# A change to a kernel

A Trainium2 kernel in raw Bass. Each change is traced through the code before it is run; then its result is given, and at the end why.

## The inputs

From the reference program:

~~~python
D_MODEL = 1024
BATCH = 1
SEQ = 1024
DEPTH = 2
N_MIXERS = 2
N_GDN_LAYERS = (DEPTH + N_MIXERS - 1) // N_MIXERS
N_GLA_LAYERS = DEPTH // N_MIXERS
CHUNK = 64
CONV_K = 4
GDN_HEADS = 8
GDN_DK = 128
GDN_DV = 256
GDN_KEY = GDN_HEADS * GDN_DK
GDN_VAL = GDN_HEADS * GDN_DV
GDN_QKV = 2 * GDN_KEY + GDN_VAL
GDN_IN = GDN_QKV + GDN_VAL + 2 * GDN_HEADS
GLA_HEADS = 4
GLA_DK = 128
GLA_DV = 256
GLA_KEY = GLA_HEADS * GLA_DK
GLA_VAL = GLA_HEADS * GLA_DV
GLA_RANK = 16
GLA_GATE_NORM = 16.0
GLA_IN = 2 * GLA_KEY + 2 * GLA_VAL + GLA_RANK
DEEP_ALPHA = (2.0 * DEPTH) ** 0.25
DEEP_BETA = (8.0 * DEPTH) ** -0.25
LN_EPS = 1e-5
RMS_EPS = 1e-6
L2_EPS = 1e-6
DEPTH_2 = 1
N_META = 16
BLOCK = 128
PAD = BLOCK - N_META
WINDOW = 128
A_HEADS = 8
A_KV_HEADS = 2
A_HEAD_DIM = 64
B_HEADS = 8
B_HEAD_DIM = 64
B_Q_RANK = 256
B_KV_RANK = 128
IDX_HEADS = 4
IDX_DIM = 64
TOPK_MAX = 256
N_BUCKETS = 32
MAX_DISTANCE = 128
TOTAL_HEADS = A_HEADS + B_HEADS
EPS = 1e-6
NEG = -1e30
def setup_inputs(seed=0):
    out = dict(first_inputs(seed))
    for name, value in second_inputs(seed + 1).items():
        if name != "x":
            out[name + "_2"] = value
    return out
def setup_inputs(seed=0):
    import zlib
    import numpy as np
    out = dict(_drawn_inputs(seed))
    spreads = {}
    factors = {'gdn_norm_w': 8.0,
     'gla_b_gk': 4.798,
     'gla_norm_w': 8.0,
     'attn_norm_g_2': 3.48,
     'b_gates_2': 8.0,
     'q_norm_g_2': 8.0,
     'kv_norm_g_2': 7.266,
     'idx_k_ln_g_2': 6.475,
     'idx_k_ln_b_2': 8.0,
     'sinks_2': 64.0,
     'rel_bias_2': 2.988,
     'ffn_norm_g_2': 6.584}
    for name, (base, spread) in spreads.items():
        noise = np.random.default_rng([zlib.crc32(name.encode()), seed]).standard_normal(out[name].shape)
        drawn = base * np.exp(spread * noise) if base else spread * noise
        out[name] = jnp.asarray(drawn.astype(out[name].dtype))
    for name, factor in factors.items():
        out[name] = (out[name] * factor).astype(out[name].dtype)
    return out
~~~

## The kernel

This version passes the check below. Parts that the changes do not touch are left out, as marked.

~~~python
import math
from contextlib import ExitStack
import numpy as np
import concourse.bass as bass
from concourse import mybir
F32 = mybir.dt.float32
I32 = mybir.dt.int32
ALU = mybir.AluOpType
ACT = mybir.ActivationFunctionType
AX = mybir.AxisListType
T = 1024
D = 1024
# ... lines 13 to 22 left out
NSLOT = 4
# ... lines 24 to 37 left out
class Queue:
    def __init__(self, sem):
        self.sem, self.ops, self.n, self.seen, self.pending = sem, [], 0, {}, []
    def do(self, fn, after=(), inc=True):
# ... lines 42 to 56 left out
        self.ops.append((waits, fn, inc))
        return (self.sem, self.n)
    def last(self):
        if not self.n:
            return None
        assert self.ops[-1][2]
        return (self.sem, self.n)
def program(nc, I, out, stop_after=None):
    ctx = ExitStack()
    with ctx:
# ... lines 67 to 69 left out
        def sem(name):
            s = ctx.enter_context(nc.semaphore(name))
            sem_names.append(s)
            return len(sem_names) - 1
        PE, AC, DV, PL, SP = (Queue(sem(f"s_{n}")) for n in ("pe", "act", "dve", "pool", "sp"))
        engines = [PE, AC, DV, PL]
        def mm(o, l, r, start, stop, after=(), inc=False):
            return PE.do(lambda e: e.matmul(o, l, r, start=start, stop=stop), after, inc)
        def tr(o, i, ident, after=(), inc=False):
            return PE.do(lambda e: e.transpose(o, i, ident), after, inc)
        def act(o, i, f, after=(), bias=0.0, scale=1.0, acc=None):
            if acc is None:
                return AC.do(lambda e: e.activation(o, i, f, bias=bias, scale=scale), after)
            return AC.do(lambda e: e.activation(o, i, f, bias=bias, scale=scale, accum_out=acc), after)
        def ts(o, i, s1, s2, o0, o1=None, after=(), q=None):
            if o1 is None:
                return (q or DV).do(lambda e: e.tensor_scalar(o, i, s1, None, o0), after)
            return (q or DV).do(lambda e: e.tensor_scalar(o, i, s1, s2, o0, o1), after)
        def stt(o, i0, s, i1, o0, o1, after=()):
            return DV.do(lambda e: e.scalar_tensor_tensor(o, i0, s, i1, o0, o1), after)
        def tt(o, i0, i1, op, after=(), q=None):
            return (q or DV).do(lambda e: e.tensor_tensor(o, i0, i1, op), after)
        def cp(o, i, after=()):
            return DV.do(lambda e: e.tensor_copy(o, i), after)
        def red(o, i, op, after=()):
            return DV.do(lambda e: e.tensor_reduce(o, i, AX.X, op), after)
        def recip(o, i, after=()):
            return DV.do(lambda e: e.reciprocal(o, i), after)
        def mset(o, v, after=(), q=None):
            return (q or PL).do(lambda e: e.memset(o, v), after)
        def asel(o, i, pattern, base, mult, op, fill, after=()):
            return PL.do(lambda e: e.affine_select(out=o, in_=i, compare_op=op, fill=fill, base=base,
                                                   pattern=pattern, channel_multiplier=mult), after)
        dma_sems = {}
        def dma(o, i, key, after=(), q=None):
            if key not in dma_sems:
                dma_sems[key] = [sem(f"d_{key}"), 0]
            s = dma_sems[key]
            prev = (s[0], s[1]) if s[1] else None
            s[1] += 16
# ... lines 110 to 115 stand in the diff
                q.pending.append(all_)
            return all_
        y = sb("y", [128, NT, D])
        slots = [sb(f"w{i}", [128, 4096]) for i in range(NSLOT)]
        xT = sb("xT", [128, 8, T])
        consts = sb("consts", [128, 5 * 128])
        ident, U, ones, U16 = (consts[:, i * 128:(i + 1) * 128] for i in range(4))
# ... lines 123 to 126 left out
        def take(n):
            a = top[0]
            top[0] += n
            assert top[0] <= AR, top[0]
            return arena[:, a:a + n]
# ... lines 132 to 134 left out
        class Banks:
            def __init__(self, ids, pair=False):
                self.ids, self.at, self.pair = ids, 0, pair
            def get(self):
                i = self.ids[self.at % len(self.ids)]
                self.at += 1
                both = [2 * i, 2 * i + 1] if self.pair else [i]
                w = []
                for b in both:
                    assert freed[b] != "held", b
                    w.append(freed[b])
                    freed[b] = "held"
                return (PP[i] if self.pair else bank[i]), w, both
        def give(both, t):
            for b in both:
                freed[b] = t
# ... lines 151 to 154 left out
        def load_next(slot, after):
            i = state["next"]
            if i >= len(plan):
                return
            state["next"] += 1
            n = plan[i][2]
            slab_slot[i] = slot
            slab_ticket[i] = dma(slots[slot][:, 0:n], I["wall"][i, :, 0:n], f"w{slot}", after)
        used = [0]
        def slab(name, idx):
            i = used[0]
            used[0] += 1
            assert plan[i][:2] == (name, idx), (plan[i], name, idx)
            s = slab_slot[i]
# ... lines 169 to 177 stand in the diff
            a = cursor[0]
# ... lines 179 to 185 stand in the diff
        tU = asel(U, U, [[1, 128]], 0, -1, ALU.is_ge, 0.0, t0)
        t0 = mset(U16, 1.0 / 16.0)
        tU16 = asel(U16, U16, [[1, 128]], 0, -1, ALU.is_ge, 0.0, t0)
        tones = mset(ones, 1.0)
        tcm = mset(cm05, -0.5)
        tmask = dma(masks[:, 0:7, :], I["masks"], "masks")
        tconst = [tid, tU, tU16, tones, tcm, tmask]
        def row(o, name, n):
            return dma(o, I[name].partition_broadcast(128), name)
        def col(o, name):
            return dma(o, I[name], name)
        def rsqrt(o, i, after=()):
            n = i.shape[-1]
            return tt(o, i, cm05[0:i.shape[0], 0:n], ALU.pow, [after, tcm], q=PL)
        def interleave(gens):
            live = list(gens)
            while live:
                for g in list(live):
                    for _ in range(g[1]):
                        try:
                            next(g[0])
                        except StopIteration:
                            live.remove(g)
                            break
# ... lines 210 to 216 stand in the diff
                tp = tr(b[:, t * 128:(t + 1) * 128], og[:, t * 128:(t + 1) * 128], ident, [w, t_og, tid], t == 3)
            yield
            t_oT = tt(oT.rearrange("p (j t c) -> p j t c", j=2, t=2), b.rearrange("p (j t c) -> p j t c", j=2, t=2),
                      nwc.unsqueeze(1).unsqueeze(3).to_broadcast([128, 2, 2, 128]), ALU.mult,
                      [tp, t_nw, st.get("oT_read")])
            give(h, t_oT)
            yield
            for hf in range(2):
                b, w, h = ring.get()
                for t in range(4):
                    tp = mm(b, oT[:, t * 128:(t + 1) * 128], wo[:, t * 1024 + hf * 512:t * 1024 + hf * 512 + 512],
# ... lines 228 to 230 left out
                if first:
                    st["y"][n] = stt(yv, yv, ALPHA, b, ALU.mult, ALU.add, [tp, st["y"][n]])
                else:
                    st["y"][n] = tt(yv, yv, b, ALU.add, [tp, st["y"][n]])
                give(h, st["y"][n])
            st["oT_read"] = tp
            fin.append(tp)
        def gate_tile(n, wg, t_wg, gs, ring, fin, gs_free):
            b, w, h = ring.get()
            for k in range(8):
                tp = mm(b, xT[:, k, n * 128:(n + 1) * 128], wg[:, k * 512:(k + 1) * 512], k == 0, k == 7,
                        [w, st["xT"][n], t_wg], k == 7)
                yield
            fin.append(tp)
            t_th = act(gs, b, ACT.Tanh, [tp, gs_free], scale=0.5)
            t_gs = stt(gs, gs, 1.0, b, ALU.add, ALU.mult, t_th)
            st[("gs", n)] = t_gs
            give(h, t_gs)
            st[("gate_mm", n)] = tp
        def gated_norm(o, t_o, rq, gs, t_gs, scr, scr_free, tiny, key):
# ... lines 251 to 257 left out
            if rq is not None:
                t = tt(f, r, rq, ALU.mult, t)
            else:
                f = r
            for j in range(2):
                c = slice(j * 256, (j + 1) * 256)
                t2 = stt(gs[:, c], o[:, c], f[:, j:j + 1], gs[:, c], ALU.mult, ALU.mult, [t, t_gs, t_o])
            st[key] = t2
            return t2, tss
        def layer_norm_tile(n, g_row, b_row, t_rows, tiny):
# ... lines 268 to 272 left out
            t = ts(r[:, 0:1], mv[:, 1:2], 1e-5, None, ALU.add, None, t)
            t = rsqrt(r[:, 1:2], r[:, 0:1], t)
            t = ts(v, v, mv[:, 0:1], r[:, 1:2], ALU.subtract, ALU.mult, [t, ta])
            st["ln_free"] = t
            t = tt(v, v, g_row, ALU.mult, [t, t_rows])
            st["y"][n] = tt(v, v, b_row, ALU.add, t)
        def to_xT(n, src, t_src, pairs, free, gcol=None):
            b, w, h = pairs.get()
            for k in range(8):
                tp = tr(b[:, k * 128:(k + 1) * 128], src[:, k * 128:(k + 1) * 128], ident, [w, t_src], k == 7)
            o = xT[:, :, n * 128:(n + 1) * 128]
            v = b.rearrange("p (k c) -> p k c", k=8)
            if gcol is None:
                st["xT"][n] = act(o, v, ACT.Copy, [tp, free])
            else:
                st["xT"][n] = tt(o, v, gcol.unsqueeze(2).to_broadcast([128, 8, 128]), ALU.mult, [tp, free])
            give(h, st["xT"][n])
# ... lines 290 to 305 stand in the diff
        nwg = sm(2)
        t_nwg = col(nwg, "gdn_nw")
        wba = Wba = sb("wba", [128, 128])
        t_wba = col(wba[:, :], "w_ba")
        alr, dtr = sm(8), sm(8)
        t_al = row(alr, "gdn_a_log", 8)
        t_dt = row(dtr, "gdn_dt_bias", 8)
        beta, gg, gc, eg, ekd, egl = (sm(64) for _ in range(6))
        tmp = sm(64)
        rqk = sm(32)
# ... lines 316 to 359 stand in the diff
            wv, t_wv, s_v = slab("gdn_v", g)
            pairs = Banks([0, 1], pair=True)
            spare = Banks([6])
            vpair = Banks([2], pair=True)
            acc_free = [group_end, group_end]
            sq_b, sq_w, sq_h = spare.get()
            t_qk = []
            t_v = None
            conv = [(wqk, t_wqk, i) for i in range(4)] + [(wv, t_wv, i) for i in range(4)]
            late = []
# ... lines 370 to 376 stand in the diff
                give(h, t)
                acc_free[a] = tp
                return t
            def finish_q(i, a, acc, t_s):
# ... lines 381 to 395 stand in the diff
                    drop(s_v, tp)
                a = i % 2
                acc = accs[a]
                f = g * 8 + i
                t = act(acc, b, ACT.Copy, [tp, acc_free[a], t_cw], scale=cw[:, f, 3:4])
                for s_ in range(1, 4):
                    t = stt(acc[:, s_:], b[:, 0:T - s_], cw[:, f, 3 - s_:4 - s_], acc[:, s_:], ALU.mult, ALU.add, [t, tp])
                give(h, t)
                if i < 4:
                    t_s = act(qk[:, i, :], acc, ACT.Silu, [t, group_end])
                    t_qk.append(t_s)
                    late.append(lambda i=i, a=a, acc=acc, t_s=t_s: t_qk.append(finish_q(i, a, acc, t_s)))
# ... lines 408 to 415 stand in the diff
            t = tt(rqk, rqk, cm05[:, 0:32], ALU.pow, [t, tcm, group_end], q=PL)
            t = ts(rqk[:, 0:16], rqk[:, 0:16], 128.0 ** -0.5, None, ALU.mult, None, t)
            rq = rqk[:, 0:16].rearrange("p (j n) -> p n j", j=2)
            rk = rqk[:, 16:32].rearrange("p (j n) -> p n j", j=2)
            t_r = t
            h0 = 2 * g
            def two(a):
                return v3(a)[:, :, h0:h0 + 2]
            def pj(a):
                return a.rearrange("p (n j) -> p n j", n=8)
            t = tt(pj(s_A), two(beta), rk, ALU.mult, [t_r, t_dec, group_end])
            t2 = tt(pj(s_kbe), pj(s_A), two(eg), ALU.mult, t)
            t3 = tt(pj(s_kd), two(ekd), rk, ALU.mult, t2)
            t4 = cp(pj(tmp16), rq, t3)
            t_sc = [t, t2, t3, t4, t_r]
# ... lines 431 to 438 stand in the diff
                cs = slice(n * 128, (n + 1) * 128)
                prev = rec.get(("T", n - 1))
                prev2 = rec.get(("R", n - 2))
                tu = [ts(rhsU[:, j * 128:(j + 1) * 128], U, v3(gg)[:, n, h0 + j:h0 + j + 1], None, ALU.mult, None,
                         [t_g, tU, prev], q=PL) for j in range(2)]
                b, w, h = tb.get()
                for j in range(2):
                    tp1 = tr(b[:, j * 128:(j + 1) * 128], qk[:, 2 + j, cs], ident, [w, t_all], j == 1)
                tp = mm(b[:, 256:512], ones, rhsU, True, True, tu, True)
# ... lines 448 to 451 left out
                for j in range(2):
                    c = slice(j * 128, (j + 1) * 128)
                    rr.append(ts(dt_[:, c], b[:, 256 + j * 128:384 + j * 128], v3(gc)[:, n, h0 + j:h0 + j + 1], 0.0,
                                 ALU.subtract, ALU.min, [tp, prev, t_dec]))
                for j in range(2):
                    c = slice(j * 128, (j + 1) * 128)
                    t_kbe.append(ts(kbe[:, c], b[:, c], pj(s_kbe)[:, n, j:j + 1], None, ALU.mult, None, [tp1, prev, t_all]))
                t = act(dt_, dt_, ACT.Exp, rr)
                for j in range(2):
                    c = slice(j * 128, (j + 1) * 128)
                    t_kd.append(act(kd[p][:, c], b[:, c], ACT.Copy, [tp1, prev2, t_all, rr, t_kbe],
                                    scale=pj(s_kd)[:, n, j:j + 1]))
                give(h, [t_kd, rr, t_kbe])
                t_D = asel(dt_.rearrange("p (j c) -> p j c", j=2), dt_.rearrange("p (j c) -> p j c", j=2),
                           [[0, 2], [1, 128]], 0, -1, ALU.is_ge, 0.0, t)
                b, w, h = tb.get()
                for j in range(2):
                    mm(b[:, j * 128:(j + 1) * 128], qk[:, 2 + j, cs], qk[:, 2 + j, cs], True, True, [w, t_all])
# ... lines 470 to 542 left out
            def recur(n, fin):
                p = n % 2
                cs = slice(n * 128, (n + 1) * 128)
                ready = rec[("T", n)]
# ... lines 547 to 571 left out
                if n < 7:
# ... lines 573 to 577 left out
                    if n:
                        t_s = [stt(S[:, j * 256:(j + 1) * 256], S[:, j * 256:(j + 1) * 256],
                                   v3(egl)[:, n, h0 + j:h0 + j + 1], b[:, j * 256:(j + 1) * 256], ALU.mult, ALU.add,
                                   [tp, t_S, rec["S_read"]]) for j in range(2)]
                    else:
                        t_s = [cp(S, b, [tp, group_end])]
                    give(h, t_s)
                    rec["S"] = t_s
                b, w, h = rb.get()
                for j in range(2):
                    e = slice(j * 256, (j + 1) * 256)
                    tp = mm(b[:, e], qkT[p][:, j * 128:(j + 1) * 128], vnew[:, e], True, True, [w, t_vn, ready], j == 1)
                rec["vnew_read"] = tp
                rec[("R", n)] = tp
                yield
                if n:
                    t_o = tt(ob, o1s, b, ALU.add, [tp, t_o1, st.get("ob_read")])
                else:
                    t_o = cp(ob, b, [tp, st.get("ob_read")])
                give(h, t_o)
                t_og, rec["o1_read"] = gated_norm(ob, t_o, pj(tmp16)[:, n, :], gs[p], st[("gs", n)], o1s, t_o,
                                                  (ss_, ms_, r_, f_), "gn_free")
                st["ob_read"] = t_og
                rec[("og", n)] = t_og
            rec["banks"] = Banks([6, 7])
            fin = []
            if g == 0:
                st["oT_read"] = None
            def gate(n):
                return gate_tile(n, wg, t_wg, gs[n % 2], fill_ring, fin, [rec.get(("og_read", n - 2)), group_end])
            def emit_out(n):
                yield from norm_out(n, gs[n % 2], rec[("og", n)], wo, t_wo, nwg, t_nwg, oT, fill_ring, g == 0, fin)
                rec[("og_read", n)] = fin[-1]
            def fill(n):
                if n >= 1:
# ... lines 613 to 623 stand in the diff
                if n == 6:
# ... lines 625 to 631 stand in the diff
        pr = Banks([0, 1, 2, 3], pair=True)
        for n in range(8):
            layer_norm_tile(n, gb[0], gb[1], t_rows, ln_tiny)
            to_xT(n, y[:, n, :], st["y"][n], pr, group_end)
        group_end = barrier()
        def finish(t_out):
            names = list(sem_names)
            block = ctx.enter_context(nc.Block())
            def play(q, e):
                for waits, fn, inc in q.ops:
                    for s, v in waits:
                        e.wait_ge(names[s], v)
                    i = fn(e)
# ... lines 645 to 647 left out
            def _(e):
# ... lines 649 to 652 left out
            def _(e):
                play(PE, e)
            @block.vector
            def _(e):
                play(DV, e)
            @block.scalar
            def _(e):
                play(AC, e)
            @block.gpsimd
            def _(e):
                play(PL, e)
        def dump():
            o3 = out.rearrange("(n p) d -> p n d", p=128)
            return [dma(o3, y[:, :, :], "out", [st["y"], barrier()])]
# ... lines 667 to 670 left out
        gk = take(2048).rearrange("p (n c) -> p n c", n=8)
        lowT = take(1024)
        qk = take(4096).rearrange("p (j t) -> p j t", j=4)
        vtok = take(4096).rearrange("p (n e) -> p n e", n=8)
        bb, kdf = take(256), take(256)
        Fs = [take(256), take(256)]
        qe, kd, AT, eb = ([take(256), take(256)] for _ in range(4))
        ob, S, oT = (take(512) for _ in range(3))
        gs = [take(512), take(512)]
        rows = take(512)
        mi = masks[:, :, :].bitcast(I32)
        t_mi = dma(mi, I["imasks"], "mi", group_end)
        wlow = wba[:, :]
        t_wlow = dma(wlow, I["w_low"], "w_ba", group_end)
        wup = rows[0:17, 0:512]
        t_wup = [dma(rows[0:16, 0:512], I["w_up"], "wup", group_end), dma(rows[16:17, 0:512], I["b_gk"], "bgk", group_end)]
        ss_, ms_, r_, f_ = (sm(2) for _ in range(4))
        nwg = sm(2)
        t_nwg = ts(nwg, nwg, 0.5, None, ALU.mult, None, dma(nwg, I["gla_nw"], "gla_nw", group_end))
        pr = Banks([0], pair=True)
        b, w, h = pr.get()
        t_one = mset(lowT[0:32, :], 1.0, group_end)
        for hf in range(2):
            for k in range(8):
                tp = mm(b[0:16, hf * 512:hf * 512 + 512], wlow[:, k * 16:(k + 1) * 16], xT[:, k, hf * 512:hf * 512 + 512],
                        k == 0, k == 7, [w, t_wlow, st["xT"]], hf == 1 and k == 7)
        t_low = act(lowT[0:16, :], b[0:16, :], ACT.Copy, [tp, t_one])
        give(h, t_low)
        t_z = [mset(AT[0], 0.0, group_end), mset(AT[1], 0.0, group_end)]
        gk_end = barrier()
        group_end = gk_end
        for g in range(2):
# ... lines 703 to 708 stand in the diff
                if i == 3:
# ... lines 710 to 738 stand in the diff
            tb = Banks([2, 3, 4, 5])
            rec = {"banks": Banks([6, 7])}
            h0 = 2 * g
            def t_phase(n):
                p = n % 2
                cs = slice(n * 128, (n + 1) * 128)
                prev = rec.get(("T", n - 1))
                prev2 = rec.get(("R", n - 2))
                b, w, h = tb.get()
                for j in range(2):
                    tp = mm(b[:, j * 128:(j + 1) * 128], gk[:, n, j * 128:(j + 1) * 128], U16, True, True,
                            [w, t_gk, tU16], j == 1)
# ... lines 751 to 754 left out
                t_eb = act(eb[p], bb, ACT.Exp, [t_b, prev2])
                t = [ts(kdf[:, j * 128:(j + 1) * 128], bb[:, j * 128:(j + 1) * 128], bb[:, j * 128 + 127:j * 128 + 128],
                        None, ALU.subtract, None, [t_b, prev]) for j in range(2)]
                t_ek = act(kdf, kdf, ACT.Exp, t, scale=-1.0)
                e3 = kdf.rearrange("p (j c) -> p j c", j=2)
                t_qe = tt(qe[p].rearrange("p (j c) -> p j c", j=2), qk[:, 0:2, cs],
                          eb[p].rearrange("p (j c) -> p j c", j=2), ALU.mult, [t_eb, t_qk, prev2])
                t_kf = tt(kdf.rearrange("p (j c) -> p j c", j=2), qk[:, 2:4, cs], e3, ALU.mult, [t_ek, t_qk, prev])
                yield
                b, w, h = tb.get()
                for j in range(2):
                    tp = tr(b[:, j * 128:(j + 1) * 128], kdf[:, j * 128:(j + 1) * 128], ident, [w, t_kf], j == 1)
# ... lines 767 to 769 left out
                b, w, h = tb.get()
                for j in range(2):
                    tp = mm(b[:, j * 128:(j + 1) * 128], qk[:, 2 + j, cs], qk[:, j, cs], True, True, [w, t_qk], j == 1)
                A3 = AT[p].rearrange("p (j c) -> p j c", j=2)
                def pick(l, b, h, tp, t_at):
                    m = mi[:, l, :].unsqueeze(1).to_broadcast([128, 2, 128])
                    d = b[:, 0:256].rearrange("p (j c) -> p j c", j=2)
                    t = DV.do(lambda e: e.copy_predicated(A3, m, d), [tp, t_at, t_mi, prev2, t_z])
                    give(h, t)
# ... lines 779 to 805 stand in the diff
                rec["F0"], rec["F1"] = t_F
                rec[("T", n)] = [t_at, t_kd, t_qe, t_kf, tp]
            def recur(n, fin):
                p = n % 2
                ready = rec[("T", n)]
                rb = rec["banks"]
                t_S = rec.get("S")
                b, w, h = rb.get()
                for j in range(2):
                    e = slice(j * 256, (j + 1) * 256)
                    c = slice(j * 128, (j + 1) * 128)
                    tp = mm(b[:, e], AT[p][:, c], vtok[:, n, e], True, n == 0, [w, ready, t_vs], n == 0 and j == 1)
                    if n:
                        tp = mm(b[:, e], qe[p][:, c], S[:, e], False, True, t_S, j == 1)
                yield
                t_o = cp(ob, b, [tp, st.get("ob_read"), group_end])
                t_og, t_scr = gated_norm(ob, t_o, None, gs[p], st[("gs", n)], b, t_o, (ss_, ms_, r_, f_), "gn_free")
                give(h, [t_og, t_scr])
                st["ob_read"] = [t_og, t_scr]
                rec[("og", n)] = t_og
                t_sr = tp
                if n < 7:
                    b, w, h = rb.get()
                    for j in range(2):
                        e = slice(j * 256, (j + 1) * 256)
                        tp = mm(b[:, e], kd[p][:, j * 128:(j + 1) * 128], vtok[:, n, e], True, True, [w, ready, t_vs], j == 1)
                    yield
                    if n:
                        t_s = [stt(S[:, j * 256:(j + 1) * 256], S[:, j * 256:(j + 1) * 256],
                                   eb[p][:, j * 128 + 127:j * 128 + 128], b[:, j * 256:(j + 1) * 256], ALU.mult, ALU.add,
                                   [tp, t_S, t_sr]) for j in range(2)]
                    else:
                        t_s = [cp(S, b, [tp, group_end])]
                    give(h, t_s)
                    rec["S"] = t_s
                    rec[("R", n)] = [tp, t_s, t_sr]
                else:
                    rec[("R", n)] = [tp]
            fin = []
            def gate(n):
                return gate_tile(n, wg, t_wg, gs[n % 2], fill_ring, fin, [rec.get(("og_read", n - 2)), group_end])
            def emit_out(n):
                yield from norm_out(n, gs[n % 2], rec[("og", n)], wo, t_wo, nwg, t_nwg, oT, fill_ring, g == 0, fin)
                rec[("og_read", n)] = fin[-1]
            def fill(n):
                if n >= 1:
# ... lines 852 to 860 stand in the diff
                if n == 6:
# ... lines 862 to 868 stand in the diff
        cursor[0] = 0
        ln_tiny = (sm(12), sm(2), sm(2))
        for n in range(8):
            layer_norm_tile(n, gb[0], gb[1], t_rows, ln_tiny)
        group_end = barrier()
# ... lines 874 to 880 left out
        ckvT, ikT, akT = take(NKEY), take(NKEY), take(NKEY)
        ckv = take(1152).rearrange("p (n c) -> p n c", n=9)
        av = take(1152).rearrange("p (n c) -> p n c", n=9)
        iqT = take(2048).rearrange("p (t c) -> p t c", t=2)
        aqT = take(4096).rearrange("p (t c) -> p t c", t=4)
        bqnT = take(2048).rearrange("p (t c) -> p t c", t=2)
        mT = take(128)
        free_at = top[0]
        hnb = [take(1024), take(1024)]
        bqn = take(256)
        ikn = [take(128), take(128)]
        vec = [take(384), take(384)]
        rows_b = take(512)
# ... lines 894 to 897 left out
        t_g = dma(gcol, I["attn_g"], "attn_g", group_end)
        t_qng = dma(qng, I["q_norm_g"], "qng", group_end)
        t_kvg = dma(kvg, I["kv_norm_g"].partition_broadcast(128), "kvg", group_end)
# ... lines 901 to 920 left out
        def rms_rows(src, dst, p, t_src, dst_free, tn, n_feat, eps=1e-6):
# ... lines 922 to 939 left out
        ring = Banks([0, 1])
# ... lines 941 to 979 left out
        pairs = Banks([2, 3], pair=True)
# ... lines 981 to 1054 left out
        group_end = barrier()
# ... lines 1056 to 1094 left out
        def swa(i):
            cs = slice(i * 128, (i + 1) * 128)
            k0, ln, bo = (16 + 128 * (i - 1), 256, 0) if i else (0, 144, 112)
            for j in range(4):
# ... lines 1099 to 1122 left out
                first = 128 if i else 16
# ... lines 1124 to 1147 left out
        def index(i):
# ... lines 1149 to 1157 left out
            t_w = []
# ... lines 1159 to 1183 left out
        def mla(i):
# ... lines 1185 to 1206 left out
            def scores(hd):
# ... lines 1208 to 1210 left out
                t_s = []
# ... lines 1212 to 1265 left out
            for hd in range(1, 8):
                gens = [scores(hd), values(hd - 1)]
# ... lines 1268 to 1276 left out
        for i in range(8):
            gens = [(mla(i), 1), (swa(i), 1)]
# ... lines 1279 to 1281 left out
        group_end = barrier()
# ... lines 1283 to 1291 left out
        t_g = dma(gcol, I["ffn_g"], "attn_g", group_end)
# ... lines 1293 to 1298 left out
        ring = Banks([0, 1, 2, 3])
# ... lines 1300 to 1362 left out
        group_end = barrier()
# ... lines 1364 to 1369 left out
        pairs = Banks([0, 1, 2, 3], pair=True)
        for t0_, nt in FF_HALVES:
            t_a = []
# ... lines 1373 to 1384 left out
            ring = Banks([0, 1, 2, 3])
            for n in range(8):
                for hf in range(2):
                    b, w, h = ring.get()
                    for t_ in range(nt):
                        wt, tw, _ = dn[t_ // 4]
# ... lines 1391 to 1444 left out
    for name, g, _ in slab_plan():
# ... lines 1446 to 1526 left out
~~~

## The check

Each version is built for the chip and then run in the instruction-level simulator with its race detector on. The run must end, and the outputs must be finite and agree with the reference within bounds. A version can fail by a data race, a semaphore race, a deadlock, NaN or inf, wrong values, a read of memory that it has not written, or a refusal by the build. The simulator fills memory that was never written with NaN and refuses most reads of bytes that still belong to an earlier tile.

## Change 1, to the kernel above

~~~diff
--- before.py
+++ after.py
@@ -110,6 +110,8 @@
             k = s[0]
             (q or SP).do(lambda e: e.dma_start(o, i).then_inc(sem_names[k], 16), [after, prev], inc=False)
             return (s[0], s[1])
+        def marks():
+            return [q.last() for q in engines]
         def barrier():
             all_ = [q.last() for q in engines]
             for q in engines + [SP]:
@@ -169,9 +171,8 @@
             return slots[s], slab_ticket[i], s
         def drop(s, t):
             load_next(s, t)
-        t_xT = dma(xT[:, :, :], I["xT"], "xT")
-        for i in range(NSLOT):
-            load_next(i, None)
+        t_x0 = dma(xT[:, :, 0:512], I["xT"][:, :, 0:512], "xT0")
+        load_next(0, None)
         small = sb("small", [128, 768])
         cursor = [0]
         def sm(n):
@@ -179,7 +180,6 @@
             cursor[0] += n
             assert cursor[0] <= 768, cursor[0]
             return small[:, a:a + n]
-        t_y = dma(y[:, :, :], I["x"].rearrange("(n p) d -> p n d", p=128), "y")
         t0 = mset(consts[:, 0:128], 0.0)
         tid = asel(ident, ident, [[-1, 128]], 0, 1, ALU.not_equal, 1.0, t0)
         t0 = mset(U, 1.0)
@@ -210,7 +210,7 @@
         def run(g):
             for _ in g:
                 pass
-        st = {"xT": [t_xT] * 8, "y": [t_y] * 8}
+        st = {}
         def norm_out(n, og, t_og, wo, t_wo, nwc, t_nw, oT, ring, first, fin):
             b, w, h = ring.get()
             for t in range(4):
@@ -290,16 +290,16 @@
             return tp
         qk = take(4096).rearrange("p (j t) -> p j t", j=4)
         vtok = take(4096).rearrange("p (n e) -> p n e", n=8)
-        shared = take(2048)
-        accs = [shared[:, 0:1024], shared[:, 1024:2048]]
-        Am = shared[:, 0:1792].rearrange("p (l c) -> p l c", l=7)
-        kbe = shared[:, 1792:2048]
-        rhsU, dt_, BT, A, Wb = (take(256) for _ in range(5))
+        Am = take(1792).rearrange("p (l c) -> p l c", l=7)
+        kbe, rhsU, dt_, BT, A, Wb = (take(256) for _ in range(6))
         kd = [take(256) for _ in range(2)]
         qkT = [take(256) for _ in range(2)]
         nwT = [take(256) for _ in range(2)]
         XX = [take(512) for _ in range(2)]
-        vnew, o1s, ob, S, oT = (take(512) for _ in range(5))
+        shared = take(2048)
+        accs = [shared[:, 0:1024], shared[:, 1024:2048]]
+        vnew, o1s, ob, oT = (shared[:, i * 512:(i + 1) * 512] for i in range(4))
+        S = take(512)
         gs = [take(512) for _ in range(2)]
         cw = sm(128).rearrange("p (t k) -> p t k", t=32)
         t_cw = col(cw, "conv_w")
@@ -316,44 +316,57 @@
         s_kbe, s_kd, s_A, tmp16 = (sm(16) for _ in range(4))
         ss_, ms_, r_, f_ = (sm(2) for _ in range(4))
         ln_tiny = (sm(12), sm(2), sm(2))
+        t_x1 = dma(xT[:, :, 512:1024], I["xT"][:, :, 512:1024], "xT1")
+        st["xT"] = [t_x0] * 4 + [t_x1] * 4
+        for i in range(1, NSLOT):
+            load_next(i, None)
+        st["y"] = [dma(y[:, :, :], I["x"].rearrange("(n p) d -> p n d", p=128), "y")] * 8
         t = ts(nwg, nwg, 0.5, None, ALU.mult, None, t_nwg)
         t_nwg = t
         def v3(a, k=8):
             return a.rearrange("p (n h) -> p n h", n=8)
-        b0 = Banks([6, 7])
-        b, w, h = b0.get()
-        for n in range(8):
-            for k in range(8):
-                tp = mm(b[:, n * 16:(n + 1) * 16], xT[:, k, n * 128:(n + 1) * 128], wba[:, k * 16:(k + 1) * 16],
-                        k == 0, k == 7, [w, t_xT, t_wba], n == 7 and k == 7)
-        bv = b[:, 0:128].rearrange("p (n c) -> p n c", n=8)
-        t_beta = act(v3(beta), bv[:, :, 0:8], ACT.Sigmoid, tp)
-        t_a = tt(v3(gg), bv[:, :, 8:16], dtr.unsqueeze(1).to_broadcast([128, 8, 8]), ALU.add, [tp, t_dt, t_beta])
-        give(h, [t_beta, t_a])
-        t = stt(tmp, gg, -1.0, gg, ALU.mult, ALU.min, t_a)
-        t = act(tmp, tmp, ACT.Exp, t)
-        t = act(tmp, tmp, ACT.Ln, t, bias=1.0)
-        t_sp = stt(gg, gg, 0.0, tmp, ALU.max, ALU.add, t)
-        t_ea = act(alr, alr, ACT.Exp, t_al)
-        t_g = stt(v3(gg), v3(gg), -1.0, alr.unsqueeze(1).to_broadcast([128, 8, 8]), ALU.mult, ALU.mult, [t_sp, t_ea])
-        b, w, h = b0.get()
-        mm(b[:, 0:64], U, gg, True, True, [w, t_g, tU], False)
-        tp = mm(b[:, 64:128], ones, gg, True, True, tones, True)
-        t_gc = cp(gc, b[:, 0:64], tp)
-        t_eg = act(eg, b[:, 0:64], ACT.Exp, [tp, t_gc])
-        t_egl = act(egl, b[:, 64:128], ACT.Exp, tp)
-        t = tt(tmp, b[:, 64:128], gc, ALU.subtract, [tp, t_gc, t_eg, t_egl])
-        give(h, [t, t_egl])
-        t_ekd = act(ekd, tmp, ACT.Exp, t)
-        t_dec = [t_beta, t_gc, t_eg, t_egl, t_ekd]
-        def feature_tile(w, c, width, pairs, after):
+        def decays():
+            b0 = Banks([7])
+            b, w, h = b0.get()
+            for n in range(8):
+                for k in range(8):
+                    tp = mm(b[:, n * 16:(n + 1) * 16], xT[:, k, n * 128:(n + 1) * 128], wba[:, k * 16:(k + 1) * 16],
+                            k == 0, k == 7, [w, st["xT"][n], t_wba], n == 7 and k == 7)
+            bv = b[:, 0:128].rearrange("p (n c) -> p n c", n=8)
+            t_beta = act(v3(beta), bv[:, :, 0:8], ACT.Sigmoid, tp)
+            t_a = tt(v3(gg), bv[:, :, 8:16], dtr.unsqueeze(1).to_broadcast([128, 8, 8]), ALU.add, [tp, t_dt, t_beta])
+            give(h, [t_beta, t_a])
+            t = stt(tmp, gg, -1.0, gg, ALU.mult, ALU.min, t_a)
+            t = act(tmp, tmp, ACT.Exp, t)
+            t = act(tmp, tmp, ACT.Ln, t, bias=1.0)
+            t_sp = stt(gg, gg, 0.0, tmp, ALU.max, ALU.add, t)
+            t_ea = act(alr, alr, ACT.Exp, t_al)
+            t_g = stt(v3(gg), v3(gg), -1.0, alr.unsqueeze(1).to_broadcast([128, 8, 8]), ALU.mult, ALU.mult, [t_sp, t_ea])
+            b, w, h = b0.get()
+            mm(b[:, 0:64], U, gg, True, True, [w, t_g, tU], False)
+            tp = mm(b[:, 64:128], ones, gg, True, True, tones, True)
+            t_gc = cp(gc, b[:, 0:64], tp)
+            t_eg = act(eg, b[:, 0:64], ACT.Exp, [tp, t_gc])
+            t_egl = act(egl, b[:, 64:128], ACT.Exp, tp)
+            t = tt(tmp, b[:, 64:128], gc, ALU.subtract, [tp, t_gc, t_eg, t_egl])
+            give(h, [t, t_egl])
+            t_ekd = act(ekd, tmp, ACT.Exp, t)
+            t_dec = [t_beta, t_gc, t_eg, t_egl, t_ekd]
+            return t_beta, t_g, t_dec
+        def feature_steps(w, c, width, pairs, after, got):
             b, wt, h = pairs.get()
             for hf in range(2):
                 for k in range(8):
+                    if k % 3 == 2:
+                        yield
                     tp = mm(b[:, hf * 512:hf * 512 + 512], w[:, k * width + c:k * width + c + 128],
                             xT[:, k, hf * 512:hf * 512 + 512], k == 0, k == 7,
                             [wt, after, st["xT"][hf * 4:hf * 4 + 4]], hf == 1 and k == 7)
-            return b, tp, h
+            got += [b, tp, h]
+        def feature_tile(w, c, width, pairs, after):
+            got = []
+            run(feature_steps(w, c, width, pairs, after, got))
+            return got
         group_end = None
         for g in range(4):
             wqk, t_wqk, s_qk = slab("gdn_qk", g)
@@ -370,7 +383,7 @@
             def finish_v(i, a, acc, t_s):
                 b, w, h = vpair.get()
                 for n in range(8):
-                    tp = tr(b[:, n * 128:(n + 1) * 128], acc[:, n * 128:(n + 1) * 128], ident, [w, t_s], n == 7)
+                    tp = tr(b[:, n * 128:(n + 1) * 128], acc[:, n * 128:(n + 1) * 128], ident, [w, t_s, tid], n == 7)
                 hd = 2 * g + i // 2
                 t = tt(vtok[:, :, i * 128:(i + 1) * 128], b.rearrange("p (n c) -> p n c", n=8),
                        v3(beta)[:, :, hd:hd + 1].to_broadcast([128, 8, 128]), ALU.mult, [tp, t_beta, group_end])
@@ -381,15 +394,16 @@
                 t_sq = act(acc, qk[:, i, :], ACT.Square, [t_s])
                 for n in range(8):
                     tp = mm(sq_b[:, i * 8 + n:i * 8 + n + 1], acc[:, n * 128:(n + 1) * 128], ones[:, 0:1], True, True,
-                            [sq_w, t_sq], n == 7)
+                            [sq_w, t_sq, tones], n == 7)
                 acc_free[a] = tp
                 return tp
             t_vs = []
-            for i, (w_, t_w, c) in enumerate(conv):
-                b, tp, h = feature_tile(w_, c * 128, 512, pairs, t_w)
-                for fn in late:
-                    fn()
-                late = []
+            def convolve(i, w_, t_w, c):
+                got = []
+                yield from feature_steps(w_, c * 128, 512, pairs, t_w, got)
+                b, tp, h = got
+                while late:
+                    late.pop(0)()
                 if i == 3:
                     drop(s_qk, tp)
                 if i == 7:
@@ -408,8 +422,12 @@
                 else:
                     t_s = act(acc, acc, ACT.Silu, t)
                     late.append(lambda i=i, a=a, acc=acc, t_s=t_s: t_vs.append(finish_v(i - 4, a, acc, t_s)))
-            for fn in late:
-                fn()
+            for i in range(4):
+                run(convolve(i, *conv[i]))
+            if g == 0:
+                t_beta, t_g, t_dec = decays()
+            while late:
+                late.pop(0)()
             t = ts(rqk, sq_b[:, 0:32], 1e-6, None, ALU.add, None, t_qk)
             give(sq_h, t)
             rtmp = tmp[:, 0:32]
@@ -431,8 +449,8 @@
             wg, t_wg, s_g = slab("gdn_gate", g)
             wo, t_wo, s_o = slab("gdn_out", g)
             fill_ring = Banks([0, 1])
-            tb = Banks([2, 3, 4, 5])
-            t_all = [t_qk, t_sc, t_vs]
+            tb = Banks([6, 7])
+            t_all = [t_qk, t_sc]
             rec = {}
             def t_phase(n):
                 p = n % 2
@@ -613,11 +631,18 @@
                     yield from emit_out(n - 1)
                 if n + 1 < 8:
                     yield from gate(n + 1)
-            for k_ in range(8):
-                st.pop(("gs", k_), None)
-            interleave([(t_phase(0), 1), (gate(0), 1)])
+            def values_steps():
+                for i in range(4, 8):
+                    yield from convolve(i, *conv[i])
+                while late:
+                    late.pop(0)()
+            def first():
+                yield from gate(0)
+                yield from recur(0, fin)
+            interleave([(t_phase(0), 1), (values_steps(), 1)])
+            tb = Banks([2, 3, 4, 5])
             for n in range(8):
-                gens = [(recur(n, fin), 1), (fill(n), 1)]
+                gens = [(recur(n, fin) if n else first(), 1), (fill(n), 1)]
                 if n + 1 < 8:
                     gens.insert(0, (t_phase(n + 1), 1))
                 interleave(gens)
@@ -625,7 +650,8 @@
                     drop(s_g, st[("gate_mm", 7)])
             run(emit_out(7))
             drop(s_o, fin[-1])
-            group_end = barrier()
+            group_end = marks()
+        group_end = barrier()
         gb = [accs[0], accs[1]]
         t_rows = [dma(gb[0], I["ln_g0"].partition_broadcast(128), "lng", group_end),
                   dma(gb[1], I["ln_b0"].partition_broadcast(128), "lnb", group_end)]
@@ -703,6 +729,20 @@
             wqk, t_wqk, s_qk = slab("gla_qk", g)
             wv, t_wv, s_v = slab("gla_v", g)
             pairs = Banks([0, 1], pair=True)
+            ring = Banks([6, 7])
+            t_gk = []
+            for n in range(8):
+                b, w, h = ring.get()
+                tp = mm(b[:, 0:256], lowT[0:17, n * 128:(n + 1) * 128], wup[:, g * 256:(g + 1) * 256], True, True,
+                        [w, t_low, t_wup], True)
+                t_gk.append(cp(gk[:, n, :], b[:, 0:256], [tp, group_end]))
+                give(h, t_gk[-1])
+            g2 = gk.rearrange("p n c -> p (n c)")
+            x2 = vtok.rearrange("p n e -> p (n e)")[:, 0:2048]
+            t = stt(x2, g2, -1.0, g2, ALU.mult, ALU.min, [t_gk, group_end])
+            t = act(x2, x2, ACT.Exp, t)
+            t = act(x2, x2, ACT.Ln, t, bias=1.0)
+            t_gk = stt(g2, g2, 0.0, x2, ALU.min, ALU.subtract, t)
             t_qk = []
             for i in range(4):
                 b, tp, h = feature_tile(wqk, i * 128, 512, pairs, t_wqk)
@@ -710,29 +750,19 @@
                     drop(s_qk, tp)
                 t_qk.append(act(qk[:, i, :], b, ACT.Copy, [tp, group_end], scale=128.0 ** -0.5 if i < 2 else 1.0))
                 give(h, t_qk[-1])
-            ring = Banks([6, 7])
-            t_gk = []
-            for n in range(8):
-                b, w, h = ring.get()
-                tp = mm(b[:, 0:256], lowT[0:17, n * 128:(n + 1) * 128], wup[:, g * 256:(g + 1) * 256], True, True,
-                        [w, t_low, t_wup], True)
-                x_ = Fs[n % 2]
-                t = cp(gk[:, n, :], b[:, 0:256], [tp, group_end])
-                give(h, t)
-                t = stt(x_, gk[:, n, :], -1.0, gk[:, n, :], ALU.mult, ALU.min, [t, t_gk[n - 2] if n > 1 else None, group_end])
-                t = act(x_, x_, ACT.Exp, t)
-                t = act(x_, x_, ACT.Ln, t, bias=1.0)
-                t_gk.append(stt(gk[:, n, :], gk[:, n, :], 0.0, x_, ALU.min, ALU.subtract, t))
             ring = Banks([4, 5])
             t_vs = []
-            for n in range(8):
-                b, w, h = ring.get()
-                for k in range(8):
-                    tp = mm(b, xT[:, k, n * 128:(n + 1) * 128], wv[:, k * 512:(k + 1) * 512], k == 0, k == 7,
-                            [w, t_wv, st["xT"][n]], k == 7)
-                t_vs.append(cp(vtok[:, n, :], b, [tp, group_end]))
-                give(h, t_vs[-1])
-            drop(s_v, tp)
+            def values_steps():
+                for n in range(8):
+                    b, w, h = ring.get()
+                    for k in range(8):
+                        tp = mm(b, xT[:, k, n * 128:(n + 1) * 128], wv[:, k * 512:(k + 1) * 512], k == 0, k == 7,
+                                [w, t_wv, st["xT"][n]], k == 7)
+                        if k % 2:
+                            yield
+                    t_vs.append(cp(vtok[:, n, :], b, [tp, group_end, t_gk]))
+                    give(h, t_vs[-1])
+                drop(s_v, tp)
             wg, t_wg, s_g = slab("gla_gate", g)
             wo, t_wo, s_o = slab("gla_out", g)
             fill_ring = Banks([0, 1])
@@ -779,27 +809,34 @@
                     return t
                 t_at = pick(7, b, h, tp, None)
                 yield
-                t_F = [[rec.get("F0"), t_gk], [rec.get("F1"), t_gk]]
-                for l in range(7):
+                t_F = [rec.get("F0"), rec.get("F1")]
+                def prepare(l):
                     m_ = 1 << l
                     x_ = 128 // m_
+                    F_ = Fs[l % 2]
                     bv = bb.rearrange("p (x t m) -> p x t m", t=2, m=m_)
-                    Fv = Fs[l % 2].rearrange("p (x t m) -> p x t m", t=2, m=m_)
+                    Fv = F_.rearrange("p (x t m) -> p x t m", t=2, m=m_)
                     ref = bv[:, :, 0, m_ - 1:m_].to_broadcast([128, x_, m_])
                     t_e = [tt(Fv[:, :, 0, :], ref, bv[:, :, 0, :], ALU.subtract, [t_b, t_F[l % 2]]),
                            tt(Fv[:, :, 1, :], bv[:, :, 1, :], ref, ALU.subtract, [t_b, t_F[l % 2]])]
-                    t_e = act(Fs[l % 2], Fs[l % 2], ACT.Exp, t_e)
+                    t_e = act(F_, F_, ACT.Exp, t_e)
                     t_f = []
                     for half, lo in ((0, 2), (1, 0)):
                         for j in range(2):
                             src = qk[:, lo + j, cs].rearrange("p (x t m) -> p x t m", t=2, m=m_)[:, :, half, :]
                             xs = slice(j * (x_ // 2), (j + 1) * (x_ // 2))
-                            t_f.append(tt(Fv[:, xs, half, :], src, Fv[:, xs, half, :], ALU.mult,
-                                          [t_e, t_qk, t_F[l % 2]]))
+                            t_f.append(tt(Fv[:, xs, half, :], src, Fv[:, xs, half, :], ALU.mult, [t_e, t_qk]))
+                    return t_f
+                ready = {0: prepare(0)}
+                for l in range(7):
+                    yield
+                    if l < 6:
+                        ready[l + 1] = prepare(l + 1)
+                    yield
                     b, w, h = tb.get()
                     for j in range(2):
                         f_ap = Fs[l % 2][:, j * 128:(j + 1) * 128]
-                        tp = mm(b[:, j * 128:(j + 1) * 128], f_ap, f_ap, True, True, [w, t_f], j == 1)
+                        tp = mm(b[:, j * 128:(j + 1) * 128], f_ap, f_ap, True, True, [w, ready[l]], j == 1)
                     t_F[l % 2] = tp
                     yield
                     t_at = pick(l, b, h, tp, t_at)
@@ -852,9 +889,14 @@
                     yield from emit_out(n - 1)
                 if n + 1 < 8:
                     yield from gate(n + 1)
-            interleave([(t_phase(0), 1), (gate(0), 1)])
+            def first():
+                yield from gate(0)
+                yield from recur(0, fin)
+            tb = Banks([6, 7])
+            interleave([(t_phase(0), 1), (values_steps(), 1)])
+            tb = Banks([2, 3, 4, 5])
             for n in range(8):
-                gens = [(recur(n, fin), 1), (fill(n), 1)]
+                gens = [(recur(n, fin) if n else first(), 1), (fill(n), 1)]
                 if n + 1 < 8:
                     gens.insert(0, (t_phase(n + 1), 1))
                 interleave(gens)
@@ -862,7 +904,8 @@
                     drop(s_g, st[("gate_mm", 7)])
             run(emit_out(7))
             drop(s_o, fin[-1])
-            group_end = barrier()
+            group_end = marks()
+        group_end = barrier()
         gb = [arena[:, 0:1024], arena[:, 1024:2048]]
         t_rows = [dma(gb[0], I["ln_g1"].partition_broadcast(128), "lng", group_end),
                   dma(gb[1], I["ln_b1"].partition_broadcast(128), "lnb", group_end)]
~~~

### Trace

1. Hunks, in order.
- `marks()` lists each engine queue's last ticket, without the `pending` entry that `barrier()` leaves on every queue.
- The `xT` load splits into keys `xT0` and `xT1`. Slabs 1 to 3 and `y` load later, and `st` starts empty.
- Arena: `Am` and `kbe` get their own space; `vnew, o1s, ob, oT` become views of `shared`, as `accs` are.
- The decay block becomes `decays()` on bank 7; `feature_tile` becomes a generator plus a wrapper.
- `finish_v` and `finish_q` gain `tid` and `tones`. The conv loop becomes `convolve`, with tiles 4 to 7 interleaved with `t_phase(0)`.
- `t_all` loses `t_vs`; `tb` is `[6, 7]`, then `[2, 3, 4, 5]`; `gate(0)` moves into `first()`.
- Both group loops end in `marks()`, with a `barrier()` after the loop.
- GLA: the gate logs are batched over `x2`, a view of `vtok`. Values become a generator, and `prepare` runs one level ahead.

2. Start. `st["xT"] = [t_x0] * 4 + [t_x1] * 4`: columns 0:512 are tiles 0 to 3 of 128, so the split matches. `load_next(0, None)` and then i = 1, 2, 3 take plan entries 0 to 3 into slots 0 to 3, as before. `st["y"]` is set before `norm_out` first runs. Each new DMA key has a semaphore of its own.

3. Arena size. Before: 2048 + 5·256 + 5·512 = 5888. After: 1792 + 6·256 + 2048 + 512 = 5888. The total is unchanged.

4. Is bank 6 or 7 taken while held? `spare.get()` holds bank 6 from the group's start. `decays` takes bank 7 twice, with a `give` between. `give(sq_h, t)` comes before `t_phase(0)` takes 6. Convolution pairs use banks 0 to 3 and `vpair` uses 4 and 5, so they are disjoint from `[6, 7]`. The printed part of `t_phase` gives each bank back before the next `get`; lines 470 to 542 are left out. `tb` is looked up when the generator runs, and it is rebound only after `interleave` has ended.

5. `first()` beside `fill(0)`: `gate(0)` takes bank 0 and `gate(1)` takes bank 1, into `gs[0]` and `gs[1]`. `recur(0)` starts after `gate(0)` has set `st[("gs", 0)]`, so the removed `pop` leaves no stale ticket in use. For n ≥ 1, `gate(n)` ends in the preceding interleave.

6. Do `accs` collide with `vnew`, `o1s`, `ob`, `oT`? Tile 6 uses `accs[0]` and tile 7 `accs[1]`. The last readers are `finish_v`'s transposes, emitted when `values_steps` drains `late`, before `recur(0)`. `t_o = cp(ob, b, [tp, ...])` waits on a later PE ticket, and the Trainium skill's TensorE page says matmuls complete in program order. The scratch `o1s` goes through `scr_free` = `t_o`, and `oT` waits on `tp` in `norm_out`. The printed accesses are ordered. The `vnew` write is in lines 547 to 571, left out.

7. Who orders `vtok` for `recur(0)` now that `t_vs` has left `t_all`? The reading lines are left out. PE's stream gives an order on its own: `t_phase(1)` takes banks 2, 3, 4 in turn, and 4 and 5 were freed by `give(h, t)` with t the `vtok` write of tile 7. That wait sits in the PE queue among the steps that `gate(0)`'s eight yields make room for, ahead of `recur(0)`. DVE's four `vtok` writes precede that ticket. No fault shows.

8. Does the lost barrier expose the next GDN group?
- `acc_free = [group_end, group_end]` guards the first `acc` writes, and marks include PE's last ticket. `qk`, `vtok`, `S` and `gs` carry `group_end`.
- `ts(rqk, ...)` waits `t_qk`, whose Silu tickets waited `group_end`.
- `rhsU` is written on Pool with `[t_g, tU, prev]`, and `prev` is None at n = 0, so an old PE read could still be running. Earlier in the same Pool queue, `tt(rqk, rqk, cm05..., [t, tcm, group_end], q=PL)` waits for all the marks, so Pool cannot reach `rhsU` before then.
- `dt_`, `kbe` and `kd` follow `tp` or `tp1`, which waited `t_all`; that includes `t_sc`, which goes back to `group_end`.
- Banks keep their `freed` tickets across groups.

9. `t_beta` and `t_dec` are assigned at g = 0 before the first `finish_v`. `decays` has its own locals and orders its PSUM readers: `t_a` waits `t_beta`, `t_eg` waits `t_gc`, and the subtraction waits `t_egl`. `late` holds `finish_q(3)` and is drained before `ts(rqk, sq_b, ...)`, so all 32 columns are written.

10. Slabs. `slab("gdn_gate")` now runs before `drop(s_v)`. At g = 0 entries 2 and 3 are already loaded; at g = 1 entries 6 and 7 came from the drops of `s_g` and `s_o` in the preceding group. Tile 7 drops `s_v` into entry 5. No lookup precedes its load.

11. GLA gates. `x2` is 2048 of `vtok`'s 4096 columns, and `g2` is 8·256 = 2048, so shapes agree. `stt(x2, ...)` waits `[t_gk, group_end]`, so old PE reads of `vtok` are done. Values wait `t_gk`, the last reader of `x2`. The result min(x,0) − ln(1+exp(−|x|)) is the old formula.

12. GLA `t_phase(0)` on 6 and 7, values on 4 and 5: disjoint. `recur(0)` sees a full `t_vs`, with `[w, ready, t_vs]`. Only the matmul bank is held across a yield.

13. `prepare`. At l = 0, `prepare(1)` writes `Fs[1]` with `rec["F1"]`. At l = 1, `prepare(2)` writes `Fs[0]` and waits `t_F[0]`, set by the matmul of level 0. At l = 5, `prepare(6)` waits the matmul of level 4. At l = 6 none is prepared. The multiply waits `t_e`, the Exp's ticket. At a group's start `t_F` is None, but `t_b` follows matmuls on `t_gk`, hence `group_end`. The next `bb` waits the T record, whose `tp` is level 6's matmul, after all `bb` reads.

14. `AT` at g = 1: `pick` waits a `tp` whose matmul waited `t_qk` and so `group_end`. `eb`, `kdf` and `qe` follow `t_b`. Layer norm rows land in `accs` or the arena only after a real `barrier()`.

15. Forecast: no certain fault was found. The riskiest new access is `rhsU` at the start of each GDN group, closed by the Pool `pow` on `rqk` with `group_end`. The reuse of `accs` as `ob` closes through PE order. What remains is the unseen middle of `t_phase` with two banks and the unseen `vtok` reads. A pass is expected.

Verdict before the run: it passes the check (chance of passing: 82 in 100).

### Result

The version passed the check.

## Why change 1 passed

A near version failed with a data race:

~~~text
RaceCondition: Single-core race (core 0)
READ(consts) without proper synchronization with prior op WRITE(consts) which is Pool instruction #12, but this READ is only synchronized with Pool instructions through #4.
Prior Instruction I-20196 :  PL Memset out=[dt.float32@consts_set+256:[[640, 128], [1, 128]]] mode=Const constant=1065353216  update:S[s_pool]++1
Current Instruction I-503 :  PE Matmult wait:S[s_act]>=3 out=[dt.float32@pp3_set:[[1024, 128], [1, 1]]] in=[dt.float32@consts_set+256:[[640, 128], [1, 1]], dt.float32@arena_set+14080:[[17792, 128], [1, 128]]] start_tensor_calc=True stop_tensor_calc=True tile_size=(128, 128) tile_position=(0, 0) 
~~~

From that version to this one:

~~~diff
--- before.py
+++ after.py
@@ -384,5 +384,5 @@
                 b, w, h = vpair.get()
                 for n in range(8):
-                    tp = tr(b[:, n * 128:(n + 1) * 128], acc[:, n * 128:(n + 1) * 128], ident, [w, t_s], n == 7)
+                    tp = tr(b[:, n * 128:(n + 1) * 128], acc[:, n * 128:(n + 1) * 128], ident, [w, t_s, tid], n == 7)
                 hd = 2 * g + i // 2
                 t = tt(vtok[:, :, i * 128:(i + 1) * 128], b.rearrange("p (n c) -> p n c", n=8),
@@ -395,5 +395,5 @@
                 for n in range(8):
                     tp = mm(sq_b[:, i * 8 + n:i * 8 + n + 1], acc[:, n * 128:(n + 1) * 128], ones[:, 0:1], True, True,
-                            [sq_w, t_sq], n == 7)
+                            [sq_w, t_sq, tones], n == 7)
                 acc_free[a] = tp
                 return tp
~~~

The riskiest spot is the read of `ones` in `finish_q`. In the kernel before the change, the decay block stood ahead of the group loop, and its `tp = mm(b[:, 64:128], ones, gg, True, True, tones, True)` made PE wait for the memset of `ones` before any convolution. The change moves that block into `decays()`, called only after `convolve` has run for tiles 0 to 3. `convolve(1)` already drains `late`, so tile 0's `finish_q` reads `ones` before `decays()` is emitted. The line that now orders it is `[sq_w, t_sq, tones]`.

The near version has only `[sq_w, t_sq]`, and its message names this pair: Pool's memset of `consts_set+256` (the third 128-column part, `ones`) against a PE matmul. The wait `S[s_act]>=3` is tile 0's Copy, Silu, Square. `arena_set+14080` is `accs[0]`, by adding up the arena.

The rule, from the message, is that a cross-engine read needs a wait covering the write. The Square orders Activation against PE and covers no Pool write of `ones`.

The added `tid` in `finish_v` answers the same kind of risk, but there `decays()` comes first and its `tones` wait covers the earlier Pool ticket `tid`, by the queue's counting. A version with only one of the two waits is not run.

On a chip. No chip run of this version is shown, and a pass in the simulator leaves that open.

The trace in hindsight. The forecast was right, but the deciding place was not tested: step 1 lists `tones`, and step 9 covers `t_beta` and the `late` drain, yet no step asks who orders `ones` for the `finish_q` calls ahead of `decays()`.

In step 8, "`tp` or `tp1`, which waited `t_all`" holds for `tp` through PE's queue order: the matmul giving `tp` waits `tu`; the transposes giving `tp1`, ahead of it on PE, carry `t_all`.

Recounted and correct: 5888 columns, 32 columns of `sq_b`, slab entries, `Fs` levels.

Step 7's banks "2, 3, 4 in turn" and the place of the wait rest on left-out lines; so do step 6's `vnew` write and step 13's `t_b`. The pass settles, for the simulator, the lost barrier and the reuse of `shared`.

To carry over. When a block whose waits came first on an engine is moved later, list the constants its waits covered and check that each use now ahead of it carries its own ticket.
